# A change to a kernel

A Trainium2 kernel in raw Bass. Each change is traced through the code before it is run; then its result is given, and at the end why.

## The inputs

From the reference program:

~~~python
D_MODEL = 2048
BATCH = 1
SEQ = 512
DEPTH = 1
DEC_BATCH = 1
DEC_SEQ = 32
PAST_LEN = 128
CHUNK = 64
LEFT_CHUNKS = 8
WINDOW = LEFT_CHUNKS * CHUNK
BAND = (LEFT_CHUNKS + 1) * CHUNK
HEAD_DIM = 128
D_A = D_MODEL // 2
N_HEADS_A = D_A // HEAD_DIM
D_M = D_MODEL // 4
N_HEADS_M = D_M // HEAD_DIM
N_MEM = 256
D_RNN = D_MODEL // 4
N_RNN_BLOCKS = 8
RNN_BLOCK = D_RNN // N_RNN_BLOCKS
CONV_B = 4
LRU_C = 8.0
D_FF = 3 * D_MODEL
CONV_F = 3
REL_CLIP = 256
EPS = 1e-6
D_MIX = D_A + D_M + D_RNN
D_IN = 3 * D_A + D_M + 2 * D_RNN
SPLITS = (D_A, 2 * D_A, 3 * D_A, 3 * D_A + D_M, 3 * D_A + D_M + D_RNN)
NEG = -1e30
kernel_name = 'hybrid_stream_chunk_encoder'
~~~

The reference program's inputs, by name, type and shape:

~~~text
x_prompt: float32 [1, 512, 2048]
x_sample: float32 [1, 32, 2048]
cache_a_k: float32 [1, 1, 128, 8, 128]
cache_a_v: float32 [1, 1, 128, 8, 128]
cache_mem_k: float32 [1, 1, 256, 4, 128]
cache_mem_v: float32 [1, 1, 256, 4, 128]
cache_b_conv: float32 [1, 1, 3, 512]
state_b_h: float32 [1, 1, 512]
cache_f_conv: float32 [1, 1, 2, 12288]
mem_prompt: float32 [1, 256, 2048]
g_attn: float32 [1, 2048]
w_in: float32 [1, 2048, 4608]
g_q_a: float32 [1, 128]
g_k_a: float32 [1, 128]
rel_table: float32 [1, 8, 513]
g_q_m: float32 [1, 128]
g_k_m: float32 [1, 128]
g_mem: float32 [1, 2048]
w_mem_kv: float32 [1, 2048, 1024]
conv_b_w: float32 [1, 4, 512]
conv_b_b: float32 [1, 512]
w_rg_a: float32 [1, 8, 64, 64]
b_rg_a: float32 [1, 512]
w_rg_i: float32 [1, 8, 64, 64]
b_rg_i: float32 [1, 512]
lru_lambda: float32 [1, 512]
w_out: float32 [1, 2048, 2048]
g_ffn: float32 [1, 2048]
w_up: float32 [1, 2048, 12288]
conv_f_w: float32 [1, 3, 12288]
conv_f_b: float32 [1, 12288]
w_down: float32 [1, 6144, 2048]
~~~

## The kernel

This version passes the check below. Parts that the changes do not touch are left out, as marked.

~~~python
from contextlib import ExitStack
import concourse.bass as bass
from concourse import mybir
ALU = mybir.AluOpType
ACT = mybir.ActivationFunctionType
F32 = mybir.dt.float32
F32R = mybir.dt.float32r
P = 128
D = 2048
KT = D // P
SEQ, DEC = 512, 32
ROWS = SEQ + DEC
HALF = ROWS // 2
BODY = SEQ - HALF
N_MEM = 256
HA, HM = 8, 4
D_A, D_M, D_RNN = HA * P, HM * P, 512
RT = D_RNN // P
PAST = 128
# ... lines 20 to 34 left out
Q_TILES = SEQ // P
TILES = Q_TILES + 1
# ... lines 37 to 90 left out
def encoder(nc, xT, memT, cache_kT, cache_v, cache_mkT, cache_mv, params, rel_table, w_in,
            w_mem_kv, w_rg_a, w_rg_i, w_out, w_up, w_down,
            yT, kT_out, vT_out, mkT_out, mvT_out, b_conv_out, b_h_out, f_conv_out):
    with ExitStack() as ctx:
        def sb(name, shape, dt=F32):
            return ctx.enter_context(nc.sbuf_tensor(name, shape, dt))
        def sem(name):
            return ctx.enter_context(nc.semaphore(name))
        up_w = ROWS + 2 * (CF - 1)
        UP_W = up_w + DEC
# ... lines 101 to 104 left out
        rows = sb("rows", [P, KT, ROWS])
# ... lines 106 to 115 left out
        rstd = sb("rstd", [P, 2, HALF])
        eps = sb("eps", [P, 1])
        zero = sb("zero", [P, 1])
        mean_rows = sb("mean_rows", [P, P])
        f_last = sb("f_last", [P, 2 * FT, 4])
        overlay = nc.sbuf_base
        def place(cursor, name, shape, dt=F32):
            size = 4
            for n in shape[1:]:
                size *= n
            t = nc.alloc_sbuf_tensor_at(name, shape, dt, offset=overlay + cursor[0])
            cursor[0] += -(-size // 32) * 32
            return t
        at_a = [0]
        ident = place(at_a, "ident", [P, P])
        mean_head = place(at_a, "mean_head", [P, P], F32R)
        z = place(at_a, "z", [P, 2, HALF])
        behind_z = list(at_a)
        sq_high = place(at_a, "sq_high", [P, 2, HALF], F32R)
        sq_low = place(at_a, "sq_low", [P, 2, HALF], F32R)
        sq, sd = place(behind_z, "sq", [P, 2, HALF]), place(behind_z, "sd", [P, 2, HALF])
        vT = place(at_a, "vT", [P, ROWS])
        memk = place(at_a, "memk", [P, HM, N_MEM])
        v_low_at = overlay + at_a[0]
        memv = place(at_a, "memv", [P, HM, 2, P])
# ... lines 141 to 146 stand in the diff
        v_rows = place(at_a, "v_rows", [P, TILES, P])
        prob = [place(at_a, f"prob{t}", [P, max(t + 1, 2) * P]) for t in range(Q_TILES)]
        prob.append(place(at_a, "prob_s", [P, N_MEM]))
        bias = place(at_a, "bias", [P, 2, SEQ])
        assert overlay + at_a[0] >= mem_x_at + 4 * KT * N_MEM
        past = place(at_a, "past", [P, 2, 4, P])
        prob_low_at = overlay + at_a[0]
        rg = place(at_a, "rg", [P, 2, RT, P])
        xb = place(at_a, "xb", [P, ROWS + 2 * (CB - 1)])
        scale_q = place(at_a, "scale_q", [P, 2])
        lam = place(at_a, "lam", [P, 7, RT])
        row_max = place(at_a, "row_max", [P, TILES])
        row_neg = place(at_a, "row_neg", [P, TILES])
        row_sum = place(at_a, "row_sum", [P, TILES])
        row_inv = place(at_a, "row_inv", [P, TILES])
        b_last = place(at_a, "b_last", [P, RT, 2 * (CB - 1)])
        h_last = place(at_a, "h_last", [P, RT, 2])
        assert overlay + at_a[0] <= nc.sbuf_top, (at_a, nc.sbuf_top - overlay)
        def over(name, shape, offset, dt=F32):
            return nc.alloc_sbuf_tensor_at(name, shape, dt, offset=offset)
        v_high = over("v_high", [P, Q_TILES, P], v_rows_at, F32R)
        v_turned = over("v_turned", [P, Q_TILES, P], v_low_at)
        v_low = over("v_low", [P, Q_TILES, P], v_low_at, F32R)
        prob_high = over("prob_high", [P, 10 * P], probT_at_a, F32R)
        prob_turned = over("prob_turned", [P, 10 * P], prob_low_at)
        prob_low = over("prob_low", [P, 10 * P], prob_low_at, F32R)
        assert 4 * 10 * P <= 4 * (2 * RT * P + ROWS + 2 * (CB - 1))
        form = K8 * HALF * 4
        assert overlay + 6 * form <= nc.sbuf_top, nc.sbuf_top - overlay
        b_forms = over("b_forms", [P, 3, 2, K8, HALF], overlay, F32R)
        bh, bl = b_forms[:, :, 0], b_forms[:, :, 1]
        s1_first = over("s1_first", [P, K8 * P], overlay + 5 * form)
        sum1 = over("sum1", [P, ROWS], overlay + 5 * form + 4 * K8 * P)
        sq1 = over("sq1", [P, ROWS], overlay + 5 * form + 4 * K8 * P + 4 * ROWS)
        t3h, t3l, t2h, t2l, t1h, t1l, t4h, t4l = (
            over(f"t{n}", [P, K8, HALF], x_at + n * form, F32R) for n in range(8))
        quarter = [over("pair0", [P, 4, K8 * P], raw_at), over("pair1", [P, 4, K8 * P], rows_at)]
        ring_h = over("ring_h", [P, 3, K8 * P], wh_at, F32R)
        ring_l = over("ring_l", [P, 3, K8 * P], wl_at, F32R)
        s1_buf = over("s1_buf", [P, K8 * P], wh_at + 12 * K8 * P)
        kept_a, kept_b, kept_c = (over(f"kept_{n}", [P, HALF], wl_at + 12 * K8 * P + 4 * HALF * c)
                                  for c, n in enumerate("abc"))
        u_at = rows_at + 16 * K8 * P + 256
        fb = over("fb", [P, 6, HALF], u_at)
        ub = over("ub", [P, 3 * up_w + 2 * cv_w], u_at + 24 * HALF)
        assert u_at + 24 * HALF + 4 * (3 * up_w + 2 * cv_w) <= rows_at + KT * ROWS * 4
        val_at, gate_at = (0, up_w), 2 * up_w
        vbuf = [ub[:, a:a + up_w] for a in val_at]
        gbuf = ub[:, gate_at:gate_at + up_w]
        gate_act = ub[:, 3 * up_w:3 * up_w + cv_w]
        rstd_pad = ub[:, 3 * up_w + cv_w:3 * up_w + 2 * cv_w]
        h_even, h_odd = rstd[:].rearrange("p c n -> p (c n)"), fb[:, 0:2, :].rearrange("p c n -> p (c n)")
        slot_size = 8 * K6 * HALF
        slot_at = [overlay, overlay + slot_size, x_at + 3 * slot_size, x_at + 2 * slot_size, x_at,
                   x_at + slot_size, x_at + 4 * slot_size, overlay + 2 * slot_size,
                   overlay + 3 * slot_size, u_at]
        fh = [over(f"fh{n}", [P, K6, HALF], a, F32R) for n, a in enumerate(slot_at)]
        fl = [over(f"fl{n}", [P, K6, HALF], a + slot_size // 2, F32R) for n, a in enumerate(slot_at)]
        fr = [over(f"fr{n}", [P, K6, HALF], a + slot_size // 2) for n, a in enumerate(slot_at)]
        pair1_d = over("pair1_d", [P, 4, K6 * P], rows_at)
        stage = [over("stage0", [P, 2, ROWS], rows_at + 16 * K6 * P),
                 over("stage1", [P, 2, ROWS], x_at + 5 * slot_size)]
# ... lines 209 to 215 stand in the diff
        first_w = over("first_w", [P, KT, 3, P], raw_at)
        mem_w = [first_w[:, :, n, :] for n in range(3)]
        mem_w += [over(f"mem_w{n + 3}", [P, KT, P], a + 64 * P * half) for n, (a, half) in
                  enumerate(((wh_at, 1), (wh_at, 0), (wh_at, 1), (wl_at, 0), (wl_at, 1)))]
        x_sum = past[:].rearrange("p a c n -> p (a c n)")[:, 0:ROWS]
        x_sq = [xb[:, CB - 1:CB - 1 + ROWS], rg[:].rearrange("p g t n -> p (g t n)")[:, 0:ROWS]]
        spread, table = probT[0:HA, 0:EXT], probT[0:HA, EXT:EXT + 2 * REL + 1]
        slots = [ctx.enter_context(nc.psum_tensor(f"out{n}", [P, 2, 512], F32)) for n in range(4)]
        scores, flip = slots[2][:, 0, :], slots[2][:, 1, :]
        means = slots[3]
        ext_dram = nc.dram_tensor("bias_by_distance", [HA, EXT], F32, kind="Internal")
        b11_dram = nc.dram_tensor("h_b11", [FT // 2, P, HALF], F32, kind="Internal")
        fb_dram = nc.dram_tensor("h_forms", [FT // 2, P, 6, HALF], F32, kind="Internal")
        skew_dram = nc.dram_tensor("bias_skewed", [HA, P, SEQ], F32, kind="Internal")
        raw_loaded = [sem("raw_loaded0"), sem("raw_loaded1")]
        hi_split = sem("hi_split")
        lo_split = sem("lo_split")
        tile_ready = sem("tile_ready")
        tile_read = sem("tile_read")
        xhi = sem("xhi")
        xlo = sem("xlo")
        rows_used = sem("rows_used")
        params_in = sem("params_in")
        conv_f_in = sem("conv_f_in")
# ... lines 240 to 249 left out
        gates_in = sem("gates_in")
        consts = sem("consts")
        set_apart = sem("set_apart")
        pool_step = sem("pool_step")
        dve_step = sem("dve_step")
        act_step = sem("act_step")
        mem_w_in = [sem(f"mem_w_in{n}") for n in range(U_QX)]
        first_x_in = sem("first_x_in")
        first_w_in = [sem(f"first_w_in{n}") for n in range(4)]
        mem_squared = sem("mem_squared")
        mem_scaled = sem("mem_scaled")
        x_squared = sem("x_squared")
        x_summed = sem("x_summed")
        sums_ready = sem("sums_ready")
        prepared = sem("prepared")
        lam_ready = sem("lam_ready")
        lam_exp = sem("lam_exp")
        squares = sem("squares")
        squares_low = sem("squares_low")
        means_ready = sem("means_ready")
        roots_ready = sem("roots_ready")
        normed = sem("normed")
        scores_ready = sem("scores_ready")
        logits_ready = sem("logits_ready")
        exps_ready = sem("exps_ready")
# ... lines 275 to 280 stand in the diff
        v_out = sem("v_out")
        mk_out = sem("mk_out")
        mv_out = [sem("mv_out0"), sem("mv_out1")]
        xb_ready = sem("xb_ready")
        b_tap = sem("b_tap")
        conv_ready = sem("conv_ready")
        gate_ready = sem("gate_ready")
        gate_open = sem("gate_open")
        decay_ready = sem("decay_ready")
        ratio_ready = sem("ratio_ready")
        scale_ready = sem("scale_ready")
        g_gelu = sem("g_gelu")
        mixed = sem("mixed")
        edges = sem("edges")
        spilled = [sem(f"spilled{n}") for n in range(4)]
        x1_squared = sem("x1_squared")
        sums_x1 = sem("sums_x1")
        x1_scaled = sem("x1_scaled")
        x1_hi = sem("x1_hi")
        x1_lo = sem("x1_lo")
        t1_made = sem("t1_made")
        t2_made = sem("t2_made")
        t3_made = sem("t3_made")
        t4_half = sem("t4_half")
        t4_made = sem("t4_made")
# ... lines 306 to 354 left out
        def keys(a, t):
            if a < HM:
                return N_MEM
            return (t + 1) * P if t < Q_TILES else PAST + DEC
        def probT_at(a, t):
            if a < HM:
                return t * N_MEM
            return t * (t + 1) // 2 * P
        def turned(t):
            at = (0, 3 * P, 5 * P, 6 * P)
            for c in range(0, t + 1, 2):
                n = min(2, t + 1 - c)
                step = at[c + 1] - at[c] if n > 1 else P
                yield flip[:, c * P:(c + n) * P].rearrange("p (b n) -> p b n", n=P), at[c] + t * P, n, step
        def blocks(buf, at, n, step):
            return buf[:, at:at + n * step].rearrange("p (b n) -> p b n", n=step)[:, :, 0:P]
        def key_block(buf, c):
            at = (0, 4 * P, 7 * P, 9 * P)[c]
            return buf[:, at:at + (Q_TILES - c) * P]
        def mem_bank(t):
            if t in (4, 5):
                return (scores, means[:, 1, :])[t - 4][:, 0:N_MEM]
            return slots[t % 2][:, t // 2 % 2, 0:N_MEM]
        def mem_vT(n):
            return (vT[:, 0:N_MEM], vT[:, N_MEM:2 * N_MEM], sq[:, 1, 0:N_MEM], sd[:, 1, 0:N_MEM])[n]
# ... lines 380 to 431 left out
        def _(sp):
# ... lines 433 to 465 left out
            def head_loads(h, hr, flips=0, logits=0):
# ... lines 467 to 471 left out
                sp.dma_start(bias[:, h % 2, :], skew_dram.ap()[hr] if isinstance(hr, int) else
                             skew_dram.ap()[bass.ds(hr, 1)].rearrange("o p n -> (o p) n")
                             ).then_inc(bias_in[h % 2], 16)
                if isinstance(hr, int):
                    keys, values = cache_kT[hr], cache_v[:, hr, :]
                else:
                    keys = cache_kT[bass.ds(hr, 1)].rearrange("o p n -> (o p) n")
                    values = cache_v[:, bass.ds(hr, 1), :]
# ... lines 480 to 484 left out
            def store_k(h, hr, more=0):
                sp.wait_ge(normed, N_HEAD + 2 * h + 2 + 2 * more)
                apart(sp, more)
                store(kT_out, hr, kT[:, :], k_out)
            def store_v(h, hr, more=0):
                sp.wait_ge(tile_read, U_HEAD + PER_H * (h + 1) + PER_H * more)
                apart(sp, more)
                store(vT_out, hr, vT[:, :], v_out)
# ... lines 493 to 549 left out
            def period(h, hr, i=0):
                u, more = U_HEAD + PER_H * h, 2 * PER_H * i
                load(u, in_w(hr * P), more)
                if h >= 1:
                    head_loads(h - 1, hr - 1, 2 * PER_A * i, 2 * TILES * i)
                if h >= 2:
                    store_v(h - 2, hr - 2, 2 * i)
                load(u + 1, in_w(hr * P + D_A), more)
                if h == 0:
                    m_past(HM - 1)
                load(u + 2, in_w(hr * P + 2 * D_A), more)
                if h >= 1:
                    store_k(h - 1, hr - 1, 2 * i)
# ... lines 563 to 736 left out
        def _(pool):
# ... lines 738 to 771 left out
            pool.wait_ge(flip_read, flips_before(HM + HA))
# ... lines 773 to 846 left out
        def _(act):
            def hi(u, more=0, tiles=0):
# ... lines 849 to 852 left out
                nc.scalar.copy(wh[:, u % 2, :], raw[:, u % 2, :]).then_inc(hi_split, 1)
            def split_rows(gain, first, end, ready, at=11, between=None, tiles=range(KT)):
                for k in tiles:
                    ready(k)
                    src, dst = rows[:, k, first:end], xh[:, k, first:end]
                    if gain is None:
                        nc.scalar.copy(dst, src).then_inc(xhi, 1)
# ... lines 860 to 872 left out
                    act.wait_ge(normed, n + more)
                if width == ROWS:
                    dst, src = out[:], means[:, :, 0:HALF]
                else:
                    dst, src = out[:, 0, 0:width], means[:, 0, 0:width]
                nc.scalar.activation(dst, src, ACT.Sqrt, bias=eps[:]).then_inc(roots_ready, 1)
            def exps(a, t, more=0):
                act.wait_ge(logits_ready, TILES * a + t + 1 + TILES * more)
                n, w = (P if t < Q_TILES else DEC), keys(a, t)
                nc.scalar.activation(prob[t][0:n, 0:w], prob[t][0:n, 0:w], ACT.Exp,
                                     bias=row_neg[0:n, t:t + 1],
                                     accum_out=row_sum[0:n, t:t + 1]).then_inc(exps_ready, 1)
            def read_prob(a, t, more=0):
                w = flips_before(a) + (2 if a >= HM else 0) + t
                act.wait_ge(flip_ready, w + 1 + PER_A * more)
                at = probT_at(a, t)
                if t < Q_TILES and a < HM:
                    n = keys(a, t)
                    nc.scalar.copy(probT[:, at:at + n], flip[:, 0:n]).then_inc(flip_read, 1)
                elif t < Q_TILES:
                    for src, *where in turned(t):
                        ins = nc.scalar.copy(blocks(prob_turned, *where), src)
                    ins.then_inc(flip_read, 1)
                    act.wait_ge(flip_read, w + 1 + PER_A * more)
                    for src, *where in turned(t):
# ... lines 898 to 908 stand in the diff
                    nc.scalar.copy(v_turned[:], flip.rearrange("p (t n) -> p t n", n=P)).then_inc(flip_read, 1)
                    act.wait_ge(flip_read, flips_before(HM + h) + 1 + PER_A * more)
                    nc.scalar.copy(v_high[:], v_turned[:]).then_inc(turned_high, 1)
                else:
                    nc.scalar.copy(v_rows[0:DEC, Q_TILES, :], flip[0:DEC, 0:P]).then_inc(flip_read, 1)
            def read_output(a, s, slot, more=0):
                w = flips_before(a + 1) - 2 + s
                act.wait_ge(flip_ready, w + 1 + PER_A * more)
                n, at = (SEQ, 0) if s == 0 else (DEC, SEQ)
                dst = rows[:, slot, at:at + n] if isinstance(slot, int) else \
                    rows[:, bass.ds(slot, 1), at:at + n].rearrange("p o n -> p (o n)")
                nc.scalar.copy(dst, flip[:, 0:n]).then_inc(flip_read, 1)
            def memory_head(m, beat):
                if beat == 8:
                    read_output(m, 1, HA + m)
                if beat == 7:
                    read_output(m, 0, HA + m)
                if 2 <= beat < 2 + TILES:
                    read_prob(m, beat - 2)
                if beat < TILES:
                    exps(m, beat)
            def band_head(h, hr, beat, i=0):
                a = HM + h
                if beat in (1, 2):
# ... lines 933 to 940 stand in the diff
                if (beat == 2) != last:
                    return
                if beat == 0:
                    act.wait_ge(xb_ready, j + 1)
                    w, b = col("conv_b_w", (CB - 1) * RT + j), col("conv_b_b", j)
                    chain.link(nc.scalar.activation(xc[:, 0:SEQ], xb[:, CB - 1:CB - 1 + SEQ],
                                                    ACT.Identity, bias=b, scale=w))
                    at = SEQ + 2 * (CB - 1)
                    nc.scalar.activation(xc[:, SEQ:ROWS], xb[:, at:at + DEC], ACT.Identity,
                                         bias=b, scale=w).then_inc(b_tap, 1)
                if beat in (2, 3):
                    n = beat - 2
                    act.wait_ge(gate_ready, 2 * j + n + 1)
                    nc.scalar.activation(halves((ga, gi)[n]), means[:, :, 0:HALF], ACT.Sigmoid,
                                         bias=col(("b_rg_a", "b_rg_i")[n], j)).then_inc(gate_open, 1)
                if beat == 4:
                    act.wait_ge(lam_ready, 1)
                    act.wait_ge(gate_open, 2 * j + 1)
                    chain.link(nc.scalar.activation(dec, ga, ACT.Exp, scale=lam[:, 6, j:j + 1]))
                    nc.scalar.activation(tan, ga, ACT.Tanh, scale=lam[:, 0, j:j + 1]
                                         ).then_inc(decay_ready, 1)
                if beat == 5:
                    act.wait_ge(ratio_ready, j + 1)
                    nc.scalar.activation(tan, tan, ACT.Sqrt, bias=zero[:]).then_inc(scale_ready, 1)
            def head_norm(beat, h, q_or_k, i=0):
                n = N_HEAD + 2 * h + q_or_k
                if beat == 0:
                    square(n, U_HEAD + PER_H * h + q_or_k, 4 * i, 2 * PER_H * i)
                else:
                    root(n, 4 * i)
# ... lines 971 to 981 left out
            def read_mem_v(n):
                act.wait_ge(flip_ready, n + 1)
                nc.scalar.copy(memv[:, n], flip[:, 0:N_MEM].rearrange("p (c n) -> p c n", c=2)
                               ).then_inc(flip_read, 1)
# ... lines 986 to 993 left out
            root(N_MEMROWS, width=N_MEM)
            for u in range(3, U_QX):
                heads = [n for what, n in mem_steps(u) if what == "k"]
                for n in heads:
                    square(N_MEMK + n, n, width=N_MEM)
# ... lines 999 to 1003 left out
                for n in heads:
                    root(N_MEMK + n, width=N_MEM)
# ... lines 1006 to 1034 left out
                    if beat == 5:
                        root(N_QM + m)
                        if m >= 1:
                            recurrence(m - 1, beat)
            for beat in range(12):
                if beat in (4, 8):
                    head_norm(0, 0, beat // 4 - 1)
                if beat in (0, 5, 8):
                    hi(U_HEAD + 1 + beat // 4)
                if beat == 0:
                    memory_head(HM - 2, 8)
                if beat < 9:
                    if beat != 5:
                        recurrence(HM - 1, beat)
                    memory_head(HM - 1, beat)
                    recurrence(HM - 1, beat, True)
                    if beat == 5:
                        head_norm(1, 0, 0)
                        recurrence(HM - 1, beat)
                if beat == 9:
                    head_norm(1, 0, 1)
            def period(h, hr, i=0):
                u, more = U_HEAD + PER_H * h, 2 * PER_H * i
                for beat in range(12):
                    if beat in (4, 8):
# ... lines 1060 to 1068 stand in the diff
                period(2, 2 * i + 2, i)
                period(3, 2 * i + 3, i)
                chain.leave(3)
            def gelu_gate(j):
                act.wait_ge(tile_read, U_GB + j + 1)
                nc.scalar.activation(z[:], z[:], ACT.Gelu_apprx_tanh).then_inc(g_gelu, 1)
            for beat in range(12):
                if beat % 4 == 0:
                    hi(U_GB + 1 + beat // 4)
                band_head(HA - 1, HA - 1, beat)
                if beat in (7, 11):
                    gelu_gate(beat // 4 - 1)
            hi(U_OUT)
            gelu_gate(2)
            def o_ready(k):
                if k == 0:
                    act.wait_ge(rows_used, 1)
                    act.wait_ge(flip_read, flips_before(HM + HA))
                if k == KT // 2:
                    act.wait_ge(tile_ready, U_OUT)
                    gelu_gate(3)
                if k >= HA + HM:
                    act.wait_ge(mixed, k - HA - HM + 1)
            split_rows(None, 0, ROWS, o_ready, 11, lambda: hi(U_OUT + 1))
            def hi_x1(k):
# ... lines 1094 to 1107 left out
            def hi_t(dst, src):
                nc.scalar.copy(dst, src).then_inc(t_hi, 1)
            def hi_op(p, i):
# ... lines 1111 to 1127 left out
                nc.scalar.copy(ring_h[:, n % 3, 0:width(i)], weight_of(p, i)).then_inc(op_hi, 1)
            def keep_a(i):
# ... lines 1130 to 1136 left out
                nc.scalar.copy(kept_a[:], x_bank(i)).then_inc(a_kept, 1)
            def keep_b(i):
# ... lines 1139 to 1141 left out
                nc.scalar.copy(kept_b[:], x_bank(i)).then_inc(b_kept, 1)
            def keep_c(i):
# ... lines 1144 to 1146 left out
                nc.scalar.copy(kept_c[:], x_bank(i)).then_inc(c_kept, 1)
            def past_f(i):
# ... lines 1149 to 1155 left out
                for buf, tile in ((vbuf[i % 2], i), (gbuf, FT + i)):
                    n = 2 * tile + PAR["past_f"]
                    ins = nc.scalar.copy(buf[:, SEQ + CF - 1:SEQ + 2 * (CF - 1)], par[:, n:n + 2])
                ins.then_inc(past_f_in, 1)
            def read_c21(i):
# ... lines 1161 to 1167 left out
                nc.scalar.copy(dst, x_bank(i)).then_inc(c21_read, 1)
            def tap_f(i, gate):
# ... lines 1170 to 1178 left out
                lasts = ub[:, n:n + 2 * (DEC + CF - 1)].rearrange("p (c n) -> p c n", c=2)[:, :, 0:CF - 1]
                nc.scalar.copy(f_last[:, tile, :].rearrange("p (c n) -> p c n", c=2), lasts
# ... lines 1181 to 1245 left out
            def hi_form(g, step):
# ... lines 1247 to 1250 left out
                nc.scalar.copy(fh[n % SLOTS_D][:], fr[n % SLOTS_D][:]).then_inc(form_hi, 1)
# ... lines 1252 to 1289 left out
        def _(dve):
# ... lines 1291 to 1359 left out
            def logits(a, t, more=0):
                n, w = (P if t < Q_TILES else DEC), keys(a, t)
# ... lines 1362 to 1367 left out
                else:
# ... lines 1369 to 1371 left out
                    first = SEQ - w if t < Q_TILES else Q_TILES * P - PAST - P
                    add = bias[0:n, h % 2, first:first + w]
                apart(dve, more)
                link(nc.vector.tensor_tensor_reduce(
                    out=prob[t][0:n, 0:w], in0=scores[0:n, 0:w], in1=add, scale=1.0, scalar=-3e38,
# ... lines 1377 to 1379 left out
            def probs(a, t, more=0):
                n, w = (P if t < Q_TILES else DEC), keys(a, t)
                dve.wait_ge(exps_ready, TILES * a + t + 1 + TILES * more)
                link(nc.vector.reciprocal(row_inv[0:n, t:t + 1], row_sum[0:n, t:t + 1]))
                nc.vector.tensor_scalar(prob[t][0:n, 0:w], prob[t][0:n, 0:w], row_inv[0:n, t:t + 1],
# ... lines 1385 to 1395 left out
            def head(a, beat, more=0):
# ... lines 1397 to 1402 left out
                if a >= HM and 4 <= beat < 4 + Q_TILES:
                    low_prob(a - HM, beat - 4, more)
            def recurrence(j, beat):
                def tap(k):
                    return col("conv_b_w", k * RT + j)
                if beat == 0:
# ... lines 1409 to 1416 left out
                    nc.vector.tensor_tensor(xb[:, at:at + DEC], src[:, 1, BODY:HALF],
# ... lines 1418 to 1422 left out
                    nc.vector.tensor_copy(b_last[:, j, CB - 1:], xb[:, at + DEC - CB + 1:at + DEC]
                                          ).then_inc(xb_ready, 1)
                if beat == 1:
                    dve.wait_ge(b_tap, j + 1)
                    dve.wait_ge(xb_ready, j + 1)
                    for k in range(CB - 2, -1, -1):
# ... lines 1429 to 1431 left out
                        ins = nc.vector.scalar_tensor_tensor(xc[:, SEQ:ROWS], xb[:, at:at + DEC],
# ... lines 1433 to 1477 left out
                link(v.tensor_scalar(L[3], L[3], 1.0 / n, None, ALU.add))
            link(v.tensor_tensor(L[3], L[3], L[4], ALU.mult))
            link(v.scalar_tensor_tensor(L[3], L[3], 2.0, L[2], ALU.mult, ALU.add))
            v.tensor_scalar(L[6], L[3], -8.0, None, ALU.mult)
            v.tensor_scalar(L[0], L[3], 8.0, None, ALU.mult).then_inc(lam_ready, 1)
            dve.wait_ge(table_in, 16)
            flat = Q_TILES * P - 1 - REL
            v.tensor_copy(spread[:, 0:flat], table[:, 2 * REL:2 * REL + 1].to_broadcast([HA, flat]))
            v.tensor_copy(spread[:, flat:EXT], table[:, 2 * REL:2 * REL - (EXT - flat):-1]
                          ).then_inc(spread_ready, 1)
            split_rows(0, "g_attn", 0, ROWS, tiles=x_tiles(2))
            row_factor(N_MEMROWS, sd, N_MEM)
            for u in range(3, U_QX - 1):
                for what, n in mem_steps(u):
                    if what == "k":
                        read_z(n, N_MEMK + n, width=N_MEM)
                    else:
                        read_v(HM + n, n, width=N_MEM)
                split_rows(0, "g_attn", 0, ROWS, tiles=x_tiles(u))
                for what, n in mem_steps(u):
                    if what == "k":
                        normalise(N_MEMK + n, memk[:, n, :], col("g_k_m"), width=N_MEM)
            for what, n in mem_steps(U_QX - 1):
                read_v(HM + n, n, width=N_MEM)
# ... lines 1502 to 1507 stand in the diff
                if m >= 1:
                    for beat in range(4):
                        recurrence(m - 1, beat)
                        if beat == 0:
                            lo(u + 1)
                        head(m - 1, beat)
                if m == 0:
                    row_factor(N_XROWS, sd)
                read_z(u, N_QM + m)
                square_low(u, m)
                if m == 0:
                    lo(u + 2)
                for beat in range(4, 8):
                    if beat == 6:
                        normalise(N_QM + m, q_m[m % 2], scale_q[:, 1:2])
                    if m >= 1:
                        recurrence(m - 1, beat)
                        head(m - 1, beat)
                        if beat == 5:
                            lo(u + 2)
            def period(h, i=0):
                u, more, a = U_HEAD + PER_H * h, 2 * PER_H * i, HM + h - 1
                for beat in range(12):
                    if beat in (4, 8):
# ... lines 1532 to 1540 left out
                    if beat == 6:
                        dve.wait_ge(scores_ready, TILES * (a + 1) + 2 * TILES * i)
                        normalise(N_HEAD + 2 * h, qT[:, :], scale_q[:, 0:1], 4 * i)
                    if beat == 10:
                        if h >= 1:
                            dve.wait_ge(k_out, 16 * h + 32 * i)
                        normalise(N_HEAD + 2 * h + 1, kT[:, :], col("g_k_a"), 4 * i)
# ... lines 1548 to 1586 left out
            def add_mix(m, mm, more=0):
                t = U_OUT + m
                dve.wait_ge(tile_ready, t + 1 + more)
                if isinstance(mm, int):
                    x = halves(rows[:, mm, :])
                else:
                    x = rows[:, bass.ds(mm, 1), :].rearrange("p o (c n) -> p (o c) n", c=2)
# ... lines 1594 to 1890 left out
        def _(pe):
            mm = nc.tensor.matmul
            def products(out, weights, high, low, first, last):
                w_high, w_low = weights
                for c, (dst, hs, ls) in enumerate(zip(out, high, low)):
                    mm(dst, w_high, hs, start=first, stop=False)
                    mm(dst, w_high, ls, start=False, stop=False)
                for c, (dst, hs) in enumerate(zip(out, high)):
                    ins = mm(dst, w_low, hs, start=False, stop=last)
                return ins
            def mem_quarter(u, n):
                for k in range(4 * n, 4 * n + 4):
                    if u == 0:
                        pe.wait_ge(mem_scaled, k + 1)
                    ins = mm(mem_bank(u), mem_w[u][:, k, :], mem_x[:, k, :],
# ... lines 1906 to 1936 left out
            def mean(n, matrix, square, more=0, width=ROWS):
                if n > 0:
                    pe.wait_ge(roots_ready, n + more)
                if width < ROWS:
                    mm(means[:, 0, 0:width], matrix, square[:, 0:width],
                       start=True, stop=True).then_inc(means_ready, 1)
                    return
                for c in range(2):
                    ins = mm(means[:, c, 0:HALF], matrix, square[:, c * HALF:(c + 1) * HALF],
                             start=True, stop=True)
                ins.then_inc(means_ready, 1)
            def flat(ap):
                return ap.rearrange("p c n -> p (c n)")
            def mem_mean(m):
                pe.wait_ge(squares, m + 1)
                mean(N_MEMK + m, mean_head[:].bitcast(F32), sq[:, 0, :], width=N_MEM)
            def head_mean(n, count, more=0):
                pe.wait_ge(squares_low, count + more)
                pe.wait_ge(roots_ready, n + more)
                for c in range(2):
                    mm(means[:, c, 0:HALF], mean_head[:], sq_high[:, c, :], start=True, stop=False)
                    ins = mm(means[:, c, 0:HALF], mean_head[:], sq_low[:, c, :], start=False, stop=True)
                ins.then_inc(means_ready, 1)
            def score(a, t, more=0):
                if a or t:
                    pe.wait_ge(logits_ready, TILES * a + t + TILES * more)
                s = a % 2
                if t == 0:
                    n = N_QM + a + 1 if a < HM else N_HEAD + 2 * (a - HM) + 2
                    pe.wait_ge(normed, n + 2 * more)
# ... lines 1967 to 1981 stand in the diff
                if w:
                    pe.wait_ge(flip_read, w + more)
            def turn(dst, src):
                n = src.shape[0]
                return nc.tensor.transpose(dst, src, ident[0:n, 0:n])
            def flip_prob(a, t, more=0):
                w = flips_before(a) + (2 if a >= HM else 0) + t
                pe.wait_ge(probs_ready, TILES * a + t + 1 + TILES * more)
                flip_free(w, PER_A * more)
                if t < Q_TILES:
                    for c in range(keys(a, t) // P):
# ... lines 1993 to 2001 stand in the diff
                flip_free(m)
                for c in range(2):
                    ins = turn(flip[:, c * P:(c + 1) * P], mem_vT(m)[:, c * P:(c + 1) * P])
                ins.then_inc(flip_ready, 1)
            def flip_v(h, s, more=0):
                pe.wait_ge(tile_read, U_HEAD + PER_H * (h + 1) + PER_H * more)
                flip_free(flips_before(HM + h) + s, PER_A * more)
                if s == 0:
                    for t in range(Q_TILES):
                        ins = turn(flip[:, t * P:(t + 1) * P], vT[:, t * P:(t + 1) * P])
                else:
                    ins = turn(flip[0:DEC, 0:P], vT[:, SEQ:ROWS])
                ins.then_inc(flip_ready, 1)
            def output(a, s, more=0):
                flip_free(flips_before(a + 1) - 2 + s, PER_A * more)
                if s == 0:
                    if a < HM:
                        for t in range(Q_TILES):
                            n = keys(a, t) // P
                            for c in range(n):
                                at = probT_at(a, t) + c * P
                                ins = mm(flip[:, t * P:(t + 1) * P], memv[:, a, c, :], probT[:, at:at + P],
                                         start=c == 0, stop=c == n - 1)
                    else:
                        pe.wait_ge(turned_low, TILES * (a - HM + 1) + TILES * more)
                        for c in range(Q_TILES):
                            out, high, low = flip[:, c * P:SEQ], key_block(prob_high, c), key_block(prob_low, c)
                            mm(out, v_high[:, c, :], high, start=c == 0, stop=False, skip_group_check=True)
                            mm(out, v_high[:, c, :], low, start=False, stop=False, skip_group_check=True)
                            ins = mm(out, v_low[:, c, :], high, start=False, stop=c == Q_TILES - 1,
                                     skip_group_check=True)
                else:
                    at = probT_at(a, Q_TILES)
                    mm(flip[:, 0:DEC], past[:, a % 2, 2, :], probT[:, at:at + DEC], start=True, stop=False)
                    if a < HM:
# ... lines 2037 to 2044 stand in the diff
                    score(m, beat)
                if 2 <= beat < 2 + TILES:
                    flip_prob(m, beat - 2)
                if beat == 7:
                    output(m, 0)
            def band_head(h, beat, i=0):
                a, more = HM + h, 2 * i
                if beat < TILES:
                    score(a, beat, more)
                if beat in (1, 2):
# ... lines 2055 to 2062 stand in the diff
                pe.wait_ge(conv_ready, j + 1)
                pe.wait_ge(roots_ready, N_QM + j + 1)
                if j or n:
                    pe.wait_ge(gate_open, 2 * j + n)
                for c in range(2):
                    ins = mm(means[:, c, 0:HALF], rg[:, n, j, :], xc[:, c * HALF:(c + 1) * HALF],
                             start=True, stop=True)
                ins.then_inc(gate_ready, 1)
            pe.wait_ge(consts, 1)
            for n in range(WARM):
                mm(means[:, 0, 0:P], mean_rows[:], mean_rows[:], start=True, stop=True)
            pe.wait_ge(consts, 6)
            def mem_between(u):
                def between(beat):
                    for n, (what, m) in enumerate(mem_steps(u)):
                        if beat != (2, 3)[n]:
                            continue
                        if what == "k":
                            mem_mean(m)
                        else:
                            flip_memory(m)
                return between
            for n in range(4):
                if n:
                    pe.wait_ge(first_w_in[n], 16)
# ... lines 2088 to 2092 left out
            mean(N_MEMROWS, mean_rows[:], mem_sum, width=N_MEM)
            for u in range(3, U_QX):
                mem_unit(u, mem_between(u))
            for m in range(HM):
                u = U_QX + 2 * m
                def q_between(beat, m=m):
# ... lines 2099 to 2105 left out
                    if beat == 0 and m >= 2:
                        output(m - 2, 1)
# ... lines 2108 to 2119 left out
            def head_unit(h, n, i=0):
                def between(beat):
                    b = 4 * n + beat
                    if h == 0:
                        if b == 0:
                            output(HM - 2, 1)
                        if b < 8:
                            memory_head(HM - 1, b)
                        if b == 8:
                            output(HM - 1, 1)
# ... lines 2130 to 2151 left out
            def last_units():
# ... lines 2153 to 2157 left out
                for u in (U_END - 2, U_END - 1):
                    pe.wait_ge(hi_split, u - U_QX + 1)
                    pe.wait_ge(tile_read, u - 1)
                    for k in range(KT):
                        for c, (a, b) in enumerate(cols):
                            ins = mm(bank(u, c), weight(wh, u, k), xl[:, k, a:b], start=k == 0, stop=False)
                        if u == U_END - 1 and k in (K8 - 1, KT - 1):
                            ins.then_inc(rows_used, 1)
                for u in (U_END - 2, U_END - 1):
                    pe.wait_ge(lo_split, u - U_QX + 1)
                    for k in range(KT):
                        for w in (wh, wl):
                            for c, (a, b) in enumerate(cols):
                                ins = mm(bank(u, c), weight(w, u, k), xh[:, k, a:b], start=False,
# ... lines 2172 to 2176 left out
            pe.wait_ge(flip_read, flips_before(HM + HA))
            def multiply(p, i):
# ... lines 2179 to 2207 left out
                for k in range(tiles):
                    w_high, w_low = (t[:, n % 3, k * P:(k + 1) * P] for t in (ring_h, ring_l))
                    mm(out, w_high, high[:, k, :], start=opens and k == 0, stop=False, skip_group_check=True)
                    mm(out, w_high, low[:, k, :], start=False, stop=False, skip_group_check=True)
                    ins = mm(out, w_low, high[:, k, :], start=False, stop=k == tiles - 1, skip_group_check=True)
# ... lines 2213 to 2232 left out
_OUTS = [("yT", (D, ROWS)), ("kT", (HA, P, ROWS)), ("vT", (HA, P, ROWS)), ("mkT", (HM, P, N_MEM)),
         ("mvT", (HM, P, N_MEM)), ("b_conv", (P, RT, 2 * (CB - 1))), ("b_h", (P, RT, 2)),
# ... lines 2235 to 2290 left out
~~~

## The check

Each version is built for the chip and then run in the instruction-level simulator with its race detector on. The run must end, and the outputs must be finite and agree with the reference within bounds. A version can fail by a data race, a semaphore race, a deadlock, NaN or inf, wrong values, a read of memory that it has not written, or a refusal by the build. The simulator fills memory that was never written with NaN and refuses most reads of bytes that still belong to an earlier tile.

## Change 1, to the kernel above

~~~diff
--- before.py
+++ after.py
@@ -141,6 +141,7 @@
         probT_at_a = overlay + at_a[0]
         probT = place(at_a, "probT", [P, 10 * P + 2 * DEC])
         mem_x_at = overlay + at_a[0]
+        qT_at = overlay + at_a[0]
         qT = place(at_a, "qT", [P, ROWS])
         kT = place(at_a, "kT", [P, ROWS])
         v_rows_at = overlay + at_a[0]
@@ -209,7 +210,9 @@
         y_rest = over("y_rest", [P, 2, ROWS], u_at + slot_size)
         assert u_at + slot_size + 8 * ROWS <= rows_at + KT * ROWS * 4 and 5 * slot_size + 8 * ROWS <= 8 * form
         xc, ga, gi, dec, tan = (rows[:, n, :] for n in range(5))
-        q_m = [rows[:, 5, :], rows[:, 6, :]]
+        q_m = [rows[:, 5, :], rows[:, 7, :]]
+        q_m_wide = [rows[:].rearrange("p k n -> p (k n)")[:, n * ROWS + SEQ:n * ROWS + SEQ + P] for n in (5, 7)]
+        q_wide = over("q_wide", [P, SEQ + P], qT_at)[:, SEQ:]
         mem_x = over("mem_x", [P, KT, N_MEM], mem_x_at)
         mem_sq = over("mem_sq", [P, KT, N_MEM], wl_at)
         mem_sum = z[:, 1, 0:N_MEM]
@@ -275,6 +278,7 @@
         probs_ready = sem("probs_ready")
         flip_ready = sem("flip_ready")
         flip_read = sem("flip_read")
+        decode_cleared = sem("decode_cleared")
         turned_high = sem("turned_high")
         turned_low = sem("turned_low")
         k_out = sem("k_out")
@@ -898,11 +902,13 @@
                         ins = nc.scalar.copy(blocks(prob_high, *where), blocks(prob_turned, *where))
                     ins.then_inc(turned_high, 1)
                 elif a < HM:
-                    nc.scalar.copy(probT[:, at:at + 2 * DEC], flip[:, 0:2 * DEC]).then_inc(flip_read, 1)
+                    nc.scalar.copy(probT[:, at:at + 2 * DEC].rearrange("p (b n) -> p b n", n=DEC),
+                                   flip[:, 0:2 * P].rearrange("p (b n) -> p b n", n=P)[:, :, 0:DEC]
+                                   ).then_inc(flip_read, 1)
                 else:
                     chain.link(nc.scalar.copy(probT[:, at:at + DEC], flip[:, 0:DEC]))
                     nc.scalar.copy(probT[0:DEC, at + DEC:at + 2 * DEC],
-                                   flip[0:DEC, DEC:2 * DEC]).then_inc(flip_read, 1)
+                                   flip[0:DEC, P:P + DEC]).then_inc(flip_read, 1)
             def read_v(h, s, more=0):
                 act.wait_ge(flip_ready, flips_before(HM + h) + s + 1 + PER_A * more)
                 if s == 0:
@@ -933,8 +939,8 @@
                     read_v(h, beat - 1, 2 * i)
                 if 3 <= beat < 3 + TILES:
                     read_prob(a, beat - 3, 2 * i)
-                if beat in (8, 9):
-                    read_output(a, beat - 8, hr, 2 * i)
+                if beat in (9, 10):
+                    read_output(a, beat - 9, hr, 2 * i)
                 if beat < TILES:
                     exps(a, beat, 2 * i)
             def recurrence(j, beat, last=False):
@@ -1060,9 +1066,11 @@
                         head_norm(0, h, beat // 4 - 1, i)
                     if beat % 4 == 0:
                         hi(u + 1 + beat // 4, more, more)
+                    if beat == 9:
+                        head_norm(1, h, 1, i)
                     band_head(h - 1, hr - 1, beat, i)
-                    if beat in (5, 9):
-                        head_norm(1, h, beat // 4 - 1, i)
+                    if beat == 5:
+                        head_norm(1, h, 0, i)
             period(1, 1)
             with act.Fori(0, 3) as i:
                 chain.enter(i, 2)
@@ -1502,6 +1510,9 @@
             lo(U_QX)
             split_rows(0, "g_attn", 0, ROWS, tiles=x_tiles(U_QX - 1))
             read_v(U_QX - 1, HM - 1, width=N_MEM)
+            v.memset(prob[Q_TILES][:], 0.0)
+            v.memset(v_rows[:, Q_TILES, :], 0.0)
+            v.memset(probT[:, 10 * P + DEC:10 * P + 2 * DEC], 0.0).then_inc(decode_cleared, 1)
             lo(U_QX + 1)
             for m in range(HM):
                 u = U_QX + 2 * m
@@ -1967,15 +1978,16 @@
                 if t == Q_TILES:
                     pe.wait_ge(past_in[s], 32 * (a // 2 + 1) + 16 * more)
                 q = q_m[s] if a < HM else qT[:, :]
+                q_decode = q_m_wide[s] if a < HM else q_wide
                 cached = flat(past[:, s, 0:2, :])
                 if t < Q_TILES:
                     key = memk[:, a, :] if a < HM else kT[:, 0:keys(a, t)]
                     ins = mm(scores[:, 0:keys(a, t)], q[:, t * P:(t + 1) * P], key, start=True, stop=True)
                 elif a < HM:
-                    ins = mm(scores[0:DEC, 0:N_MEM], q[:, SEQ:ROWS], cached, start=True, stop=True)
-                else:
-                    mm(scores[0:DEC, 0:PAST], q[:, SEQ:ROWS], cached[:, 0:PAST], start=True, stop=True)
-                    ins = mm(scores[0:DEC, PAST:PAST + DEC], q[:, SEQ:ROWS], kT[:, SEQ:ROWS],
+                    ins = mm(scores[:, 0:N_MEM], q_decode, cached, start=True, stop=True)
+                else:
+                    mm(scores[:, 0:PAST], q_decode, cached[:, 0:PAST], start=True, stop=True)
+                    ins = mm(scores[:, PAST:PAST + DEC], q_decode, kT[:, SEQ:ROWS],
                              start=True, stop=True)
                 ins.then_inc(scores_ready, 1)
             def flip_free(w, more=0):
@@ -1993,9 +2005,10 @@
                         ins = turn(flip[:, c * P:(c + 1) * P], prob[t][:, c * P:(c + 1) * P])
                 else:
                     apart(pe, more)
-                    turn(flip[:, 0:DEC], prob[t][0:DEC, 0:P])
-                    n = P if a < HM else DEC
-                    ins = turn(flip[0:n, DEC:2 * DEC], prob[t][0:DEC, P:P + n])
+                    if a == 0:
+                        pe.wait_ge(decode_cleared, 1)
+                    turn(flip[:, 0:P], prob[t][:, 0:P])
+                    ins = turn(flip[:, P:2 * P], prob[t][:, P:2 * P])
                 ins.then_inc(flip_ready, 1)
             def flip_memory(m):
                 pe.wait_ge(tile_read, HM + m + 1)
@@ -2037,8 +2050,8 @@
                         ins = mm(flip[:, 0:DEC], past[:, a % 2, 3, :], probT[:, at + DEC:at + 2 * DEC],
                                  start=False, stop=True)
                     else:
-                        ins = mm(flip[:, 0:DEC], v_rows[0:DEC, Q_TILES, :],
-                                 probT[0:DEC, at + DEC:at + 2 * DEC], start=False, stop=True)
+                        ins = mm(flip[:, 0:DEC], v_rows[:, Q_TILES, :],
+                                 probT[:, at + DEC:at + 2 * DEC], start=False, stop=True)
                 ins.then_inc(flip_ready, 1)
             def memory_head(m, beat):
                 if beat < TILES:
@@ -2055,8 +2068,8 @@
                     flip_v(h, beat - 1, more)
                 if 3 <= beat < 3 + TILES:
                     flip_prob(a, beat - 3, more)
-                if beat in (8, 9):
-                    output(a, beat - 8, more)
+                if beat in (9, 10):
+                    output(a, beat - 9, more)
             def gate(j, n):
                 if j == 0 and n == 0:
                     pe.wait_ge(gates_in, 16 * 4)
~~~

### Trace

1. The diff, hunk by hunk.
- `qT_at` names the byte where `qT` starts.
- `q_m[1]` moves from `rows` slot 6 to slot 7. `q_m_wide` views 128 columns from column 512 of slots 5 and 7. `q_wide` views columns 512:640 counted from `qT_at`.
- A semaphore `decode_cleared` is added.
- ACT `read_prob` takes the second decode block at `flip` column 128 instead of 32.
- ACT band `read_output` moves from beats 8, 9 to 9, 10. In `period`, the beat-9 root goes before `band_head`.
- DVE gains three memsets: `prob[4]`, `v_rows[:, 4]` and `probT` columns 1312:1344.
- PE decode `score` writes all 128 rows. Decode `flip_prob` turns two full 128×128 blocks after a wait at `a == 0`. The band decode output contracts over 128 rows. PE band `output` moves to beats 9, 10.

2. `q_m_wide` extents. A slot is 544 columns, so n = 5 gives columns 5·544+512 to 5·544+640: 32 real columns of slot 5 and slot 6 columns 0:96. n = 7 gives 32 columns of slot 7 and slot 8 columns 0:96. The last index is 4448, below 16·544 = 8704. The extra columns produce only score rows 32:128, and `logits` reads `scores[0:n]` with n = 32, so their values never reach a result. They need to be written and unraced.

3. Does anything write slot 6 while heads 0 and 2 score? It held x for `split_rows`. The former writer, `q_m[1]`, has moved to slot 7. The recurrence names slots 0 to 4 and, for its output, slots 12 to 15. Band head 6 writes it through `read_output` with `hr` = 6, far behind score(2, 4) through the flip chain. Head 0 reads finite x there.

4. Slot 8 is the sharper case. ACT `read_output(0, 0, 8)` writes slot 8 columns 0:512, and PE score(1, 4) reads columns 0:96. On PE, `memory_head(1, 2)` runs `flip_prob(1, 0)` before beat 4, with `flip_free(flips_before(1))`. The outputs of head 0 are the windows `flips_before(1) - 2` and `- 1`, so the wait covers both ACT reads, whose copies carry the `flip_read` increments. The write is finished before score(1, 4) is issued. Score(3, 4) reads the same bytes, and the other memory outputs go to slots 9, 10 and 11. Ordered.

5. Slot 7 as `q_m[1]`: the DVE normalise for m = 1 comes after all x rows were split, which unit `U_QX` already needs. `hr` = 7 reaches it only in the last band head. Slots 6 and 7 stand alike in the printed lines.

6. `q_wide`. `qT` takes 544·4 = 2176 bytes, which is 68·32, so `kT` follows without a gap. The view is qT columns 512:544 plus kT columns 0:96. Score at t = 0 waits `normed` up to N_HEAD+2h+2, so both are written. Could the next normalise overwrite kT under score(a, 4)? In DVE `period`, beat 6 waits `scores_ready` at TILES·(a+1), all five scores of that head, and the kT normalise is at beat 10 behind it. Safe.

7. Decode scores in PSUM: 128 stationary columns, output 256 columns, or 128 and 32, inside one bank. The wait on `logits_ready` at TILES·a+t precedes each, so the wider write meets no DVE reader of the other quadrants. The second matmul with start=True clears bits only; the first one's data stays, and neither region is accumulated further.

8. Who writes `prob[4]` rows 32:128 before the full turn? The memset does. It follows `read_v(U_QX-1, HM-1)`, which consumes the last memory projection; its wait line is left out, but a read of that bank needs the PE tile, hence every `mem_x` matmul over these bytes. Later writers touch rows 0:32 only. At the first use PE waits `decode_cleared` 1. VectorE is strict FIFO as the Trainium skill's TensorE page says, and the increment sits on the last memset. The first logits into rows 0:32 come after a later DVE increment of `normed`, PE scores and `scores_ready`, so that overlap is ordered too.

9. `v_rows[:, 4]` occupies columns 512:640 of `v_rows`; `v_high` covers 0:512 only. ACT refills rows 0:32 each head, so rows 32:128 stay zero. `probT` 1312:1344: memory heads use 0:1088, `prob_high` 0:1280. The table ends at EXT+513; its reversed slice has EXT−255 elements out of at most 513, so the end is at most 1281. The zeros survive. ACT's first write there follows a `flip_ready` issued after PE's wait.

10. Band decode values. Keys are 160, so columns 160:256 of rows 0:32 in `prob[4]` keep finite data from memory heads. They turn into `flip` partitions 32:128 of the second block. ACT copies `flip[0:DEC, P:P + DEC]`, excluding them. The contraction then has 32 true rows and 96 of zero times zero. For memory heads the strided view takes columns 0:32 and 128:160, giving probT 1024:1056 and 1056:1088 as `output` expects. The turn uses `ident[0:128, 0:128]`, and two turns fill 256 of 512 columns.

11. Beat shift. PE output(a, 0) at beat 9 needs `flip_read` from read_prob(a, 4), which ACT does at beat 7, and `turned_low`, from DVE beats 4 to 7 and the low half of v. Neither depends on ACT beat 9. ACT then does the root and read_output(0). PE output(a, 1) at beat 10 needs read_output(0). Would the root wait for a mean placed behind output(a, 1)? That would close a cycle. The PE line for `head_mean` is left out. The squares are at ACT beats 4 and 8, roots at 5 and 9, DVE normalise at 6 and 10; a mean within beat 9, before or after output(a, 0), closes nothing. No printed line places it after beat 10.

12. Window counts: order per head is still prob 0 to 4 at beats 3 to 7, then outputs 0 and 1, matching `flips_before(a + 1) - 2 + s` on both engines. The last head on ACT runs 12 beats, so 9 and 10 exist; its `gelu_gate` calls at 7 and 11 wait on `tile_read` only. The next head's `read_v(…, 0)` overwrites `v_high` after PE's output in queue order plus `flip_ready`.

13. Weighing. The riskiest new access is slot 8 columns 0:96 in score(1, 4), closed by `flip_free(w, …)` in `flip_prob(1, 0)`. The full turn of `prob[4]` is closed by the memset and `decode_cleared`. The remaining risk is the unprinted place of `head_mean` relative to output(a, 1), which would be a deadlock. The forecast is a pass.

Verdict before the run: it passes the check (chance of passing: 80 in 100).

### Result

The version read memory that it had not written, or went out of bounds.

~~~text
RuntimeError: Attempt to read data for sbuf tensor q_wide_142 (id: 111) accessed memory that's potentially conflicting with
  - qT_60 (line 126, 
~~~

## Trying a fix

The message says that a read through `q_wide` reached bytes that conflict with `qT`; it is cut after "line 126, ", so further tensors may be missing. `over("q_wide", [P, SEQ + P], qT_at)` is a third tensor. Its columns 512:544 are bytes that the DVE `normalise` wrote through `qT`, and its columns 544:640 are `kT` columns 0:96. Nothing writes through `q_wide`, so the band decode `score` reads bytes that belong to other tensors, although the order in step 6 holds. The change's `q_wide` line set this off. A repair has to let one tensor own all 128 columns. Joining `qT` and `kT` costs no space: 2176 + 2176 = 4352 bytes. Widening `qT` alone would add 384 bytes and a write. `q_m_wide` already views `rows` itself, so it needs no mending.

~~~diff
--- before.py
+++ after.py
@@ -142,7 +142,6 @@
         probT = place(at_a, "probT", [P, 10 * P + 2 * DEC])
         mem_x_at = overlay + at_a[0]
-        qT_at = overlay + at_a[0]
-        qT = place(at_a, "qT", [P, ROWS])
-        kT = place(at_a, "kT", [P, ROWS])
+        qk = place(at_a, "qk", [P, 2 * ROWS])
+        qT, kT = qk[:, 0:ROWS], qk[:, ROWS:2 * ROWS]
         v_rows_at = overlay + at_a[0]
         v_rows = place(at_a, "v_rows", [P, TILES, P])
@@ -213,5 +212,5 @@
         q_m = [rows[:, 5, :], rows[:, 7, :]]
         q_m_wide = [rows[:].rearrange("p k n -> p (k n)")[:, n * ROWS + SEQ:n * ROWS + SEQ + P] for n in (5, 7)]
-        q_wide = over("q_wide", [P, SEQ + P], qT_at)[:, SEQ:]
+        q_wide = qk[:, SEQ:SEQ + P]
         mem_x = over("mem_x", [P, KT, N_MEM], mem_x_at)
         mem_sq = over("mem_sq", [P, KT, N_MEM], wl_at)
~~~

The decode score now reads `qk` columns 512:640, written through views of that same tensor before `normed` releases the scores. Every later offset stays where it was, and the printed uses of `qT` and `kT` slice a view just as well. Risks are a left-out line that needs a tensor handle, and faults behind the first one: the shifted `output` beats against the unprinted `head_mean`, or the wider decode turn. The memory heads ran before the message, which speaks for their part. A pass is likely. Chance of passing: 80 in 100.

The patched version passed the check.

The pass confirms that the decode read may go through one tensor holding both `qT` and `kT`, and that the left-out lines accept views. The addresses, waits and data of that read are as before, so the patch only quiets the check; the patched version was not run on a chip. Nothing of the change is given up, and no other printed overlay needs mending. The shifted beats and the memsets passed with it but were not tested alone.

## Why change 1 failed

The rule that decides is the check's own: the simulator refuses most reads of bytes that still belong to another tensor, even where address and order are right. Before the change, the band decode `score` took `q[:, SEQ:ROWS]` from `qT` itself, so writer and reader shared one tensor.

Only the checker objects. At t = 0 `score` waits on `normed` up to N_HEAD+2h+2, which covers both normalises, and the decode `logits` never takes score rows 32:128. A chip would read the same addresses after the same waits.

The trace in hindsight. Step 6 is where the trace failed. It says "The view is qT columns 512:544 plus kT columns 0:96" and later concludes "so both are written". It established adjacency and order, but took a write through `qT` or `kT` as a write of `q_wide`. The check's sentence on bytes "that still belong to an earlier tile", with `over` calling `nc.alloc_sbuf_tensor_at` for a new name, pointed to the refusal. Among older overlays, `prob_turned` and `v_turned` are filled by ACT under their own names before being read.

Step 2 calls 4448 the last index; it is the exclusive end, and the last index is 4447.

Step 13 ranked slot 8 and `head_mean` as the main risks and omitted `q_wide`. The `head_mean` deadlock it left open did not occur in the patched version, which leaves the moved beats alone.

To carry over. When a change adds an overlay tensor through `alloc_sbuf_tensor_at` and reads it, find the write made under that same name; if the data were written under another tensor's name, this simulator refuses most such reads even when bytes and semaphores are right. Views sliced from one tensor do not meet this refusal where the bytes read were last written through that same tensor.
